# A change to a kernel

A Trainium2 kernel in Tile. Each change is traced through the code before it is run; then its result is given, and at the end why.

## The reference

~~~python
import jax, jax.numpy as jnp
from jax import lax
import numpy as np
D_MODEL = 1024
BATCH = 1
SEQ = 1024
DEPTH = 1
GLA_HEADS = 4
GLA_KEY_DIM = D_MODEL // 2
GLA_VALUE_DIM = D_MODEL
GLA_HEAD_K = GLA_KEY_DIM // GLA_HEADS
GLA_HEAD_V = GLA_VALUE_DIM // GLA_HEADS
GATE_RANK = 16
GATE_NORMALIZER = 16.0
CHUNK = 64
POOL_GROUPS = 4
POOL_WIDTH = D_MODEL // 2
POOL_GROUP_W = POOL_WIDTH // POOL_GROUPS
POOL_OUT_GROUP_W = D_MODEL // POOL_GROUPS
POOL_WINDOWS = (2, 4, 8, 16)
N_BRANCHES = 2
D_FF = -(-8 * D_MODEL // (3 * 256)) * 256
IN_WIDTH = 2 * GLA_KEY_DIM + 2 * GLA_VALUE_DIM + 2 * GATE_RANK + POOL_WIDTH + N_BRANCHES * D_MODEL
EPS = 1e-6
kernel_name = "bidir_gla_pool_hybrid_block"
def rmsnorm(x, g):
    xf = x.astype(jnp.float32)
    y = xf * lax.rsqrt(jnp.mean(xf * xf, axis=-1, keepdims=True) + EPS)
    return (y * g.astype(jnp.float32)).astype(x.dtype)
def gla_chunked(q, k, v, log_a, include_diag):
    bsz, heads, length, dk = q.shape
    dv = v.shape[-1]
    n = length // CHUNK
    q = q.reshape(bsz, heads, n, CHUNK, dk).astype(jnp.float32)
    k = k.reshape(bsz, heads, n, CHUNK, dk).astype(jnp.float32)
    v = v.reshape(bsz, heads, n, CHUNK, dv).astype(jnp.float32)
    b = jnp.cumsum(log_a.reshape(bsz, heads, n, CHUNK, dk).astype(jnp.float32), axis=3)
    b_last = b[:, :, :, -1:, :]
    q_e = q * jnp.exp(b)
    k_e = k * jnp.exp(-b)
    k_d = k * jnp.exp(b_last - b)
    mask = jnp.tril(jnp.ones((CHUNK, CHUNK), dtype=bool), 0 if include_diag else -1)
    scores = jnp.einsum('bhncd,bhnsd->bhncs', q_e, k_e)
    scores = jnp.where(mask, scores, 0.0)
    o_intra = jnp.einsum('bhncs,bhnse->bhnce', scores, v)
    kv = jnp.einsum('bhnsd,bhnse->bhnde', k_d, v)
    decay = jnp.exp(b_last[:, :, :, 0, :])
    def step(state, inp):
        kv_n, dec_n = inp
        return dec_n[..., None] * state + kv_n, state
    s0 = jnp.zeros((bsz, heads, dk, dv), jnp.float32)
    _, s_in = lax.scan(step, s0, (jnp.moveaxis(kv, 2, 0), jnp.moveaxis(decay, 2, 0)))
    s_in = jnp.moveaxis(s_in, 0, 2)
    o_inter = jnp.einsum('bhncd,bhnde->bhnce', q_e, s_in)
    return (o_intra + o_inter).reshape(bsz, heads, length, dv)
def to_heads(t, heads):
    bsz, length, width = t.shape
    return t.reshape(bsz, length, heads, width // heads).transpose(0, 2, 1, 3)
def multiscale_pool(u):
    bsz, length, _ = u.shape
    ug = u.reshape(bsz, length, POOL_GROUPS, POOL_GROUP_W).astype(jnp.float32)
    cs = jnp.concatenate([jnp.zeros((bsz, 1, POOL_GROUPS, POOL_GROUP_W), jnp.float32),
                          jnp.cumsum(ug, axis=1)], axis=1)
    pos = jnp.arange(length)[:, None]
    win = jnp.array(POOL_WINDOWS, dtype=jnp.int32)[None, :]
    lo = jnp.clip(pos - win // 2, 0, length)
    hi = jnp.clip(pos + win - win // 2, 0, length)
    gi = jnp.arange(POOL_GROUPS)[None, :]
    window_sum = cs[:, hi, gi] - cs[:, lo, gi]
    count = (hi - lo).astype(jnp.float32)[None, :, :, None]
    return window_sum / count - ug
def setup_inputs(seed: int = 0) -> dict:
    key = jax.random.key(seed)
    ks = jax.random.split(key, 16)
    def nrm(k, shape, scale):
        return jax.random.normal(k, shape, jnp.float32) * scale
    return {
        'x': nrm(ks[0], (BATCH, SEQ, D_MODEL), 1.0),
        'norm_mix': 1.0 + nrm(ks[1], (DEPTH, D_MODEL), 0.05),
        'w_in': nrm(ks[2], (DEPTH, D_MODEL, IN_WIDTH), D_MODEL ** -0.5),
        'w_decay_up_fwd': nrm(ks[3], (DEPTH, GATE_RANK, GLA_KEY_DIM), GATE_RANK ** -0.5),
        'b_decay_fwd': nrm(ks[4], (DEPTH, GLA_KEY_DIM), 0.1),
        'w_decay_up_bwd': nrm(ks[5], (DEPTH, GATE_RANK, GLA_KEY_DIM), GATE_RANK ** -0.5),
        'b_decay_bwd': nrm(ks[6], (DEPTH, GLA_KEY_DIM), 0.1),
        'gla_norm': 1.0 + nrm(ks[7], (DEPTH, GLA_VALUE_DIM), 0.05),
        'w_branch_gla': nrm(ks[8], (DEPTH, GLA_VALUE_DIM, D_MODEL), GLA_VALUE_DIM ** -0.5),
        'w_pool_group': nrm(ks[9], (DEPTH, POOL_GROUPS, POOL_GROUP_W, POOL_OUT_GROUP_W), POOL_GROUP_W ** -0.5),
        'pool_scale': 1.0 + nrm(ks[10], (DEPTH, D_MODEL), 0.05),
        'w_out': nrm(ks[11], (DEPTH, D_MODEL, D_MODEL), D_MODEL ** -0.5),
        'norm_ffn': 1.0 + nrm(ks[12], (DEPTH, D_MODEL), 0.05),
        'w_ffn_in': nrm(ks[13], (DEPTH, D_MODEL, 2 * D_FF), D_MODEL ** -0.5),
        'w_ffn_out': nrm(ks[14], (DEPTH, D_FF, D_MODEL), D_FF ** -0.5),
        'norm_final': 1.0 + nrm(ks[15], (D_MODEL,), 0.05),
    }
def reference(x, norm_mix, w_in, w_decay_up_fwd, b_decay_fwd, w_decay_up_bwd, b_decay_bwd,
              gla_norm, w_branch_gla, w_pool_group, pool_scale, w_out, norm_ffn,
              w_ffn_in, w_ffn_out, norm_final):
    bsz, length, _ = x.shape
    split_sizes = [GLA_KEY_DIM, GLA_KEY_DIM, GLA_VALUE_DIM, GLA_VALUE_DIM, GATE_RANK, GATE_RANK,
                   POOL_WIDTH, D_MODEL, D_MODEL]
    split_points = [int(p) for p in np.cumsum(split_sizes)[:-1]]
    for l in range(DEPTH):
        h = rmsnorm(x, norm_mix[l])
        proj = h @ w_in[l]
        q, k, v, r, lr_f, lr_b, u, g_a, g_b = jnp.split(proj, split_points, axis=-1)
        log_a_f = jax.nn.log_sigmoid((lr_f @ w_decay_up_fwd[l] + b_decay_fwd[l]).astype(jnp.float32)) / GATE_NORMALIZER
        log_a_b = jax.nn.log_sigmoid((lr_b @ w_decay_up_bwd[l] + b_decay_bwd[l]).astype(jnp.float32)) / GATE_NORMALIZER
        qh = to_heads(q, GLA_HEADS) * (GLA_HEAD_K ** -0.5)
        kh = to_heads(k, GLA_HEADS)
        vh = to_heads(v, GLA_HEADS)
        af = to_heads(log_a_f, GLA_HEADS)
        ab = to_heads(log_a_b, GLA_HEADS)
        o_fwd = gla_chunked(qh, kh, vh, af, include_diag=True)
        o_bwd = jnp.flip(gla_chunked(jnp.flip(qh, 2), jnp.flip(kh, 2), jnp.flip(vh, 2), jnp.flip(ab, 2),
                                     include_diag=False), 2)
        o = o_fwd + o_bwd
        o = o * lax.rsqrt(jnp.mean(o * o, axis=-1, keepdims=True) + EPS)
        o = o.transpose(0, 2, 1, 3).reshape(bsz, length, GLA_VALUE_DIM) * gla_norm[l].astype(jnp.float32)
        o = (o * jax.nn.silu(r.astype(jnp.float32))).astype(x.dtype)
        y_a = o @ w_branch_gla[l]
        pooled = multiscale_pool(u)
        y_b = jnp.einsum('blgc,gcd->blgd', pooled, w_pool_group[l]).reshape(bsz, length, D_MODEL)
        y_b = (y_b * pool_scale[l]).astype(x.dtype)
        merged = jax.nn.sigmoid(g_a) * y_a + jax.nn.sigmoid(g_b) * y_b
        x = x + merged @ w_out[l]
        h2 = rmsnorm(x, norm_ffn[l])
        gate, up = jnp.split(h2 @ w_ffn_in[l], 2, axis=-1)
        x = x + (jax.nn.silu(gate) * up) @ w_ffn_out[l]
    return rmsnorm(x, norm_final)
_drawn_inputs = setup_inputs
def setup_inputs(seed=0):
    import zlib
    import numpy as np
    out = dict(_drawn_inputs(seed))
    spreads = {}
    factors = {'b_decay_fwd': 5.826,
     'b_decay_bwd': 5.618,
     'gla_norm': 3.698,
     'pool_scale': 3.761,
     'norm_ffn': 3.266}
    for name, (base, spread) in spreads.items():
        noise = np.random.default_rng([zlib.crc32(name.encode()), seed]).standard_normal(out[name].shape)
        drawn = base * np.exp(spread * noise) if base else spread * noise
        out[name] = __import__('jax').numpy.asarray(drawn.astype(out[name].dtype))
    for name, factor in factors.items():
        out[name] = (out[name] * factor).astype(out[name].dtype)
    return out
~~~

## The kernel

This version passes the check below. Parts that the changes do not touch are left out, as marked.

~~~python
from contextlib import ExitStack
from functools import partial
from itertools import chain, cycle
import concourse.bass as bass
import concourse.tile as tile
from concourse import mybir
from concourse.masks import make_identity
from concourse._compat import with_exitstack
F32 = mybir.dt.float32
F32R = mybir.dt.float32r
BF16 = mybir.dt.bfloat16
U8 = mybir.dt.uint8
AF = mybir.ActivationFunctionType
ALU = mybir.AluOpType
P = 128
D = 1024
SEQ = 1024
KT = D // P
NT = SEQ // P
HALF = 512
HEADS = 4
DK = 128
DV = 256
# ... lines 24 to 32 left out
Q0, K0, V0, R0 = 0, 512, 1024, 2048
# ... lines 34 to 40 left out
PUT = 3
POOLING = 1.75
SLOTS = 39
MM_BANKS = 3
# ... lines 45 to 65 left out
):
    nc = tc.nc
    x, out = x[0], out[0]
    w_in, w_branch, w_out = w_in[0], w_branch_gla[0], w_out[0]
# ... lines 70 to 72 left out
    wts = ctx.enter_context(tc.tile_pool(name="wts", bufs=6))
    tmp = ctx.enter_context(tc.tile_pool(name="tmp", bufs=5))
    small = ctx.enter_context(tc.tile_pool(name="small", bufs=5))
    ps_mm = ctx.enter_context(tc.tile_pool(name="ps_mm", bufs=MM_BANKS, space=bass.MemoryType.PSUM))
    ps_g = ctx.enter_context(tc.tile_pool(name="ps_g", bufs=8 - MM_BANKS, space=bass.MemoryType.PSUM))
    dram = ctx.enter_context(tc.tile_pool(name="dram", bufs=1, space=bass.MemoryType.DRAM))
    ctx.enter_context(tc.manual_schedule())
    count = [0]
    def name(s):
        count[0] += 1
        return f"{s}_{count[0]}"
    def slot(dtype=F32, shape=(2, HALF), s="slot"):
        return slots.tile([P, *shape], dtype, tag="slot", name=name(s))
    def t2(width=HALF, dtype=F32, s="t"):
        return tmp.tile([P, width], dtype, tag="t2", name=name(s), padded_shape=[P, HALF + 2 * PAD])
# ... lines 88 to 91 left out
    def bank(pool, s="ps"):
        return pool.tile([P, HALF], F32, tag=pool.name, name=name(s))
    def as_f32(ap):
        return ap.bitcast(F32)
    ident = const.tile([P, P], F32, tag="ident", name="ident")
    make_identity(nc, ident)
    keepf = tmp.tile([P, HALF], F32, tag="t2", name="keepf", padded_shape=[P, HALF + 2 * PAD])
# ... lines 99 to 118 left out
    side, aside = [], []
    pending, credit = [], [0.0]
    put_off = []
    def soon(delay, *steps):
        put_off.extend([delay, step] for step in steps)
    def settle():
        while put_off:
            put_off.pop(0)[1]()
# ... lines 127 to 152 left out
    def begin(gen, delay=0.0):
        side.append([gen, delay])
    def finish_side():
        while side:
            for _ in side[0][0]:
                pass
            side.pop(0)
    def split_to(hi, lo, src, eng=nc.vector):
        nc.scalar.copy(hi, src)
        eng.tensor_tensor(lo, src, as_f32(hi), op=ALU.subtract)
    def load(src, kts, c0, width):
        per = min(HALF // width, kts)
        tiles = []
        for k0 in range(0, kts, per):
            raw = wts.tile([P, per, width], F32, tag="raw", name=name("raw"), bufs=4)
# ... lines 168 to 173 left out
    class Weights:
# ... lines 175 to 179 left out
        def split(self, raw):
            hi = wts.tile(list(raw.shape), F32R, tag="wh", name=name("wh"))[:, :, :]
            lo = wts.tile(list(raw.shape), F32R, tag="wl", name=name("wl"))[:, :, :]
            split_to(hi, lo, raw[:, :, :], nc.gpsimd if hT.tiles else nc.vector)
            self.parts.append((hi, lo))
        def finish(self):
            while len(self.parts) < len(self.todo):
# ... lines 187 to 198 stand in the diff
        if src is not None:
            loaded.append(load(*src))
    def prepare():
        if not loaded:
            fetch()
        if loaded:
            ready.append(Weights(loaded.pop(0)))
            credit[0] = -2.0
    def take(ahead=True):
        if not ready:
            prepare()
        w = ready.pop(0)
        w.finish()
# ... lines 212 to 218 stand in the diff
    def mm3(ps, a, b, first, last, onto=False):
        products(ps, a, b, first, last, onto)
        pump(ps.shape[-1] / HALF)
    class Activations:
        def __init__(self, s):
            self.s, self.tiles = s, {}
        def pair(self, kp, half):
            if (kp, half) not in self.tiles:
                self.tiles[kp, half] = (slot(F32R, s=self.s + "h"), slot(F32R, s=self.s + "l"))
            return self.tiles[kp, half]
        def __call__(self, k, half):
            return tuple(t[:, k % 2, :] for t in self.pair(k // 2, half))
    def tokens(pair, t):
        return tuple(p[:, (t % 4) * P : (t % 4 + 1) * P] for p in pair)
    def feature_major(w, act, half, kts=KT):
        ps = bank(next(mm_banks))
        for k in range(kts):
            mm3(ps[:, :], w(k), act(k, half), k == 0, k == kts - 1)
        return ps
# ... lines 238 to 253 left out
    def gain_and_split(ps, kp, t0, act, gain):
# ... lines 255 to 257 left out
        for k, (src, g) in zip(both, srcs):
            nc.scalar.activation(act(k, t0 // 4)[0][:, c], src, AF.Copy, scale=g)
        for k, (src, g) in zip(both, srcs):
            hi, lo = act(k, t0 // 4)
# ... lines 262 to 264 left out
    def to_features(xn, t0, act, gain):
        for kp in range(KT // 2):
            ps = bank(ps_g, "tr")
            for i in range(2):
                transpose_tile(ps, xn[i], i, kp)
            gain_and_split(ps, kp, t0, act, gain)
            yield 1
    xt = [slot(shape=(D,), s="x") for _ in range(4)]
    xn = [slot(shape=(D,), s="xn") for _ in range(4)]
    vec_rows = [(norm_mix, 8), (norm_ffn, 8), (gla_norm, 8), (pool_scale, 8), (b_decay_fwd, 4), (b_decay_bwd, 4)]
    n_rows = sum(n for _, n in vec_rows)
    rows = tmp.tile([n_rows, P], F32, tag="t2", name="rows")
    uraw = slot(F32, (HEADS, 2, DK), "uraw")
    lraw = slot(F32, (KT, 2 * RANK), "lraw")
    def load_x(t):
        nc.sync.dma_start(xt[t % 4][:, :], x[t * P : (t + 1) * P, :])
    def load_rows(at, v, n):
        nc.sync.dma_start(rows[at : at + n, :], v[0].rearrange("(j p) -> j p", p=P))
# ... lines 283 to 294 stand in the diff
    nc.gpsimd.memset(uraw[:, :, :, :], 0.0)
    hT = Activations("h")
    def norm_x(t):
        rs = norm_scale(xt[t % 4][:, :], xn[t % 4], "n1")
        scale_by(xn[t % 4], xt[t % 4][:, :], rs)
        if t + 4 < NT:
            load_x(t + 4)
    def norms(t0):
# ... lines 303 to 313 stand in the diff
        for i in range(2):
            raw = lraw[:, 4 * i : 4 * i + 4, :]
            nc.scalar.copy(lw[i][:, :, :3, :], raw.unsqueeze(2).broadcast_to([P, 4, 3, 2 * RANK]))
# ... lines 317 to 325 stand in the diff
    cols = const.tile([P, n_rows], F32, tag="cols", name="cols")
    nc.vector.tensor_copy(cols[:, :], vps[:, :n_rows])
    g_mix, g_ffn, g_gla, g_pool = (cols[:, 8 * i : 8 * i + 8] for i in range(4))
    b_dec = (cols[:, 32:36], cols[:, 36:40])
    norm_x(1)
    trs = [bank(ps_g, "tr") for _ in range(KT // 2)]
# ... lines 332 to 363 stand in the diff
                    ps[:, :], lw[k // 4][:, k % 4, :, :].rearrange("p a r -> p (a r)"), hT(k, half)[i],
                    start=k == 0 and i == 0, stop=k == KT - 1 and i == 1,
                )
            pump(2 / 3)
        nc.scalar.copy(lrT[:, half, :], ps[:, :])
        nc.vector.tensor_tensor(lrT[64:96, half, :], ps[64:96, :], as_f32(lrT[64:96, half, :]), op=ALU.subtract)
    deferred = []
    def later(dst, src):
        deferred.append((dst, src))
    def flush(eng=nc.sync):
        while deferred:
            eng.dma_start(*deferred.pop(0))
    UP = (1, 6, 7, 4)
    FIRST = (1, 2, 5)
    add = partial(nc.vector.tensor_tensor, op=ALU.add)
    sub = partial(nc.vector.tensor_tensor, op=ALU.subtract)
    psub = partial(nc.gpsimd.tensor_tensor, op=ALU.subtract)
    padd = partial(nc.gpsimd.tensor_tensor, op=ALU.add)
    s_out = {p: dram.tile([P, 4, HALF], F32, name=f"s_out{p}") for p in (3, 5, 6, 7)}
    t_wo = {p: dram.tile([P, 4, HALF], F32, name=f"t_wo{p}") for p in (4, 5, 6, 7)}
# ... lines 384 to 392 stand in the diff
                nc.sync.dma_start(t, src)
        yield loads, None, None
        for _ in range(2):
            yield None, None, None
    def rows_of(w, k, left=False):
        raw = [slot(s="wsum") for _ in range(2)]
# ... lines 399 to 402 left out
    def branch_jobs(k):
        (x11, x12, x21, x22), loads = rows_of(w_branch, k, True)
        yield from loads
        for op, dst, a, b, p in (
            (padd, x22, x21, x22, 5), (psub, x21, x11, x21, 7), (psub, x11, x22, x11, 6), (psub, x12, x12, x11, 3)
        ):
            yield partial(op, dst, a, b), None, s_out[p][:, k, :]
    def output_jobs(k):
        (b11, b12, b21, b22), loads = rows_of(w_out, k)
        yield from loads
        for dst, a, b, p in ((b11, b12, b11, 5), (b12, b22, b12, 7), (b22, b22, b11, 6), (b21, b21, b22, 4)):
            yield partial(psub, dst, a, b), None, t_wo[p][:, k, :]
    def unit_jobs(n):
        raw = [slot(F32, (KT, P), "fraw")[:, :, :] for _ in range(2)]
        a11, a12, a21, a22 = (t[:, 4 * j : 4 * j + 4, :].rearrange("p k c -> p (k c)") for t in raw for j in range(2))
        yield from loading(
            [w_ffn_in[:, c0 : c0 + P].rearrange("(k p) c -> p k c", p=P) for c0 in (f_order[n] * P, D_FF + f_order[n] * P)], raw
        )
        for op, p, src in (
            (None, 4, a22), (None, 1, a11), (None, 2, a12), (partial(padd, a22, a21, a22), 5, a22),
            (partial(psub, a21, a11, a21), 7, a21), (partial(psub, a11, a22, a11), 6, a11),
            (partial(psub, a12, a12, a11), 3, a12),
# ... lines 425 to 451 stand in the diff
        return [slot(F32R, s=s)[:, :, :] for s in ("trh", "trl")]
    def beside(jobs, every, put, lag):
        casts, differ = [None] * lag, None
        puts = [[] for _ in range(put)]
        while True:
            job = next(jobs, None)
            if not any((job, *casts, differ, *puts)):
                return
            for pair in puts.pop(0):
                nc.sync.dma_start(*pair)
            puts.append([])
            if differ:
                src, (hi, lo), dst = differ
                nc.vector.tensor_tensor(lo, src, as_f32(hi), op=ALU.subtract)
# ... lines 466 to 472 stand in the diff
                parts = parts_for(src)
                nc.scalar.copy(parts[0], src)
                differ = src, parts, dst
            casts.append(None)
            if job:
                op, src, dst = job
# ... lines 479 to 482 left out
                elif dst is not None:
                    puts[-1].append((dst, op.args[0]))
            yield every
    def prepare_beside(jobs, every, put=PUT, lag=1):
        aside.append([beside(chain(*jobs), every, put, lag), every])
    def finish_beside():
        while aside:
# ... lines 490 to 510 stand in the diff
            z = bank(ps_g, "z")
            nc.tensor.matmul(z[:, :], up[:, h, d, :], lrT[:, half, :], start=True, stop=True)
            bias = b_dec[d][:, h : h + 1]
            la = t2(s="la")
            nc.vector.tensor_scalar(la[:, :], z[:, :], bias, 0.0, op0=ALU.add, op1=ALU.min)
# ... lines 516 to 529 left out
        def decay(half, d):
# ... lines 531 to 540 left out
            else:
                nc.vector.memset(cs[:, 0:1], 0.0)
                nc.vector.tensor_tensor_scan(
                    cs[:, 1:], la[:, : HALF - 1], cy[:, 1:], 0.0, op0=ALU.add, op1=ALU.mult
                )
                nc.vector.tensor_tensor(tot[:, :], cs3[:, :, SUB - 1], la3[:, :, SUB - 1], op=ALU.add)
            first = cs.rearrange("p (n a c) -> p n a c", a=2, c=SUB)[:, :, 0, :]
            tot2 = tot.rearrange("p (n a) -> p n a", a=2)
# ... lines 549 to 554 stand in the diff
            nc.scalar.activation(e_q[:, d, :], cs[:, :], AF.Exp, scale=sign)
            nc.scalar.activation(cs[:, :], cs[:, :], AF.Exp, scale=-sign)
# ... lines 557 to 562 stand in the diff
            nc.gpsimd.tensor_tensor(e_q[:, d, :], e_q[:, d, :], q[:, half, :], op=ALU.mult)
            nc.gpsimd.tensor_tensor(f[:, 8:], f2[:, :, 0], f2[:, :, 1], op=ALU.mult)
        def factor(n, d, which):
            f = fac[n // 4, d]
# ... lines 567 to 573 left out
        def transposed_keys(half, d):
            kp = bank(ps_g, "kp")
            for i in range(4):
                nc.tensor.transpose(kp[:, i * P : (i + 1) * P], chunk_of(ke, 4 * half + i, d), ident[:, :])
            kt = slot(F32R, s="kt")
# ... lines 579 to 595 left out
        def scores(half):
# ... lines 597 to 604 left out
            hi, lo = (t2(dtype=F32R, s="p")[:, :] for _ in range(2))
            nc.vector.copy_predicated(sc[1][:, :], keep.rearrange("p n c -> p (n c)"), sc[0][:, :])
            split_to(hi, lo, sc[1][:, :])
            return hi, lo
        decay(1, 1)
        yield HOLD
        exponentials(1, 1)
        decay(0, 1)
# ... lines 613 to 618 stand in the diff
        apply_decay(0, 1)
        yield HOLD - 2
        exponentials(0, 0)
        kts = {(1, 1): transposed_keys(1, 1)}
        yield 1.5
# ... lines 624 to 631 stand in the diff
        sb = [slot(shape=(4, DV), s="sb") for _ in range(2)]
        old = None
        for n in range(NT - 1, 0, -1):
# ... lines 635 to 686 left out
        def normalize():
# ... lines 688 to 690 left out
            if h < HEADS - 1:
                for half in range(2):
                    later(o_out[h][:, 4 * half : 4 * half + 4, :], o[half][:, :, :])
        unscaled.append(normalize)
        if h == HEADS - 1:
            unscaled.pop()()
    o_out = [dram.tile([P, NT, DV], F32, name=f"o_out{h}") for h in range(HEADS - 1)]
    def load_o(h):
# ... lines 699 to 715 stand in the diff
            self.raw, self.w, self.cols = [], w, list(cols)
        def load(self):
            if self.cols:
                c0 = self.cols.pop(0)
                raw = slot(F32, (KT, P), "fraw")
                nc.sync.dma_start(raw[:, :, :], self.w[:, c0 : c0 + P].rearrange("(k p) c -> p k c", p=P))
                self.raw.append(raw)
        def block(self, i, j):
            return self.raw[i][:, 4 * j : 4 * j + 4, :]
        def combined(self, a, b, op):
            s = wts.tile([P, 4, P], F32, tag="raw", name=name("fs"), bufs=4)[:, :, :]
# ... lines 727 to 743 left out
        def step(self, p):
            src = self.source(p)
            hi = wts.tile([P, 4, P], F32R, tag="wh", name=name("wh"))[:, :, :]
            lo = wts.tile([P, 4, P], F32R, tag="wl", name=name("wl"))[:, :, :]
            split_to(hi, lo, src, nc.gpsimd)
            self.parts[p] = hi, lo
# ... lines 750 to 757 left out
    class Ahead:
        def __init__(self, units, sequence):
            self.units, self.coming = units, list(sequence)
        def step(self):
            if not self.coming:
                return False
            n, p = self.coming.pop(0)
            self.units[n].step(p)
            if self.coming:
                n, p = self.coming[0]
                self.units[n].source(p)
            return True
# ... lines 770 to 781 left out
    ob_out = {(i, half): dram.tile([P, 4, HALF], F32, name=f"ob_out{i}{half}") for i in range(2) for half in range(2)}
    gate_units = [(U0 + 2 * i * P, U0 + (2 * i + 1) * P) for i in range(2)]
    gate_units += [(c0 + 2 * i * P, c0 + (2 * i + 1) * P) for c0 in (GA0, GB0) for i in range(KT // 2)]
    gunits = [Unit(w_in, cols) for cols in gate_units]
# ... lines 786 to 795 stand in the diff
                tp[:, i * P : (i + 1) * P],
# ... lines 797 to 846 stand in the diff
    def pooled(g, u, hi, lo):
        width = WINDOWS[g]
        n = HALF + 2 * PAD
        for half in range(2):
            s = t2(n, s="ws")
            nc.vector.tensor_tensor(s[:, 1:n], u[half][:, : n - 1], u[half][:, 1:n], op=ALU.add)
            yield 1
            lo_p, hi_p, step = 1, n, 1
            while 2 * step < width:
# ... lines 856 to 861 left out
                s, step = a, 2 * step
# ... lines 863 to 880 left out
    def line_make():
        n = len(made)
        if n < len(line):
            while len(loads) <= n:
                line_load()
            while len(begun_sums) <= n:
                line_sums()
            made.append(line[n][2](loads[n]))
    def weight_load(src):
# ... lines 890 to 903 stand in the diff
        nc.scalar.copy(hi, src)
        soon(2, partial(nc.vector.tensor_tensor, lo, src, as_f32(hi), op=ALU.subtract))
        return [(hi[:, k, :], lo[:, k, :]) for k in range(2)]
# ... lines 907 to 914 left out
    def branch_sum(p, c):
        b11, b12, b21, b22 = (ob[i, j][c][:, :, :] for i in range(2) for j in range(2))
# ... lines 917 to 924 left out
    def branch_piece(p, c):
# ... lines 926 to 930 left out
        def sums():
            if p in (6, 7, 4):
                branch_sum(p, c)
        def make(raw):
            b = {1: ob[0, 0], 2: ob[1, 0], 3: ob[1, 1], 4: ob[1, 0], 5: ob[0, 0], 6: t2s, 7: ob[0, 1]}[p][c]
            right = data_split(b)
# ... lines 937 to 943 left out
    def merged_piece(p, c):
# ... lines 945 to 949 left out
        def sums():
            def block(i, j):
                return merged[i, j][c][:, :, :]
# ... lines 953 to 968 left out
        while g not in stored and side:
# ... lines 970 to 1004 left out
    class Gates:
# ... lines 1006 to 1013 left out
        def run(self, p):
# ... lines 1015 to 1018 left out
            part = {1: (0, 0), 6: (0, 1), 5: (1, 1)}.get(p)
# ... lines 1020 to 1052 left out
    mm_banks = cycle([ps_mm] * MM_BANKS + [ps_g] * (8 - MM_BANKS))
    for _ in range(AHEAD - 2):
# ... lines 1055 to 1058 left out
    for n, run in enumerate(gate_runs):
# ... lines 1060 to 1069 left out
        for at, (of, p) in enumerate(run):
# ... lines 1071 to 1092 left out
            elif last and at == 2:
                line_load()
                line_load()
                load_block(0, 1)
# ... lines 1097 to 1104 stand in the diff
            before(p)
            if p in first:
                banks[p in up] = [bank(pool) for pool in pools_of(p)]
            sums = banks[p in up]
            for c in range(2):
                n = base + 2 * at + c
# ... lines 1111 to 1133 left out
        for src, tiles in zip((sa_out, yb_out), gates[i, j]):
# ... lines 1135 to 1139 left out
    def merge(i, j, m, ps, s):
        if m == 0:
            merged[j, i] = [slot(s="mg") for _ in range(2)]
        dst = quarter(merged[j, i], m)
        sa, yb = (quarter(t, m) for t in gates[i, j])
        at = dst if (i, j) == (1, 1) else ps
# ... lines 1146 to 1148 left out
        nc.vector.tensor_tensor(at, ps, sa, op=ALU.mult)
# ... lines 1150 to 1168 left out
    xn = [None] * NT
# ... lines 1170 to 1172 left out
    class ReadyUnit(Unit):
# ... lines 1174 to 1177 left out
        def step(self, p):
            hi = wts.tile([P, 4, P], F32R, tag="wh", name=name("wh"))[:, :, :]
            lo = wts.tile([P, 4, P], F32R, tag="wl", name=name("wl"))[:, :, :]
            for i, t in enumerate((hi, lo)):
                nc.sync.dma_start(as_f32(t), u_out[self.n][p][:, i, :].rearrange("p (k c) -> p k c", k=4))
            self.parts[p] = hi, lo
# ... lines 1184 to 1193 left out
        hi, lo = slot(F32R, s="gh"), slot(F32R, s="gl")
        split_b.setdefault(p, []).append((hi, lo))
        nc.scalar.copy(hi[:, :, :], src)
    def low_block(p, i, src, eng=nc.vector):
        hi, lo = split_b[p][i]
# ... lines 1199 to 1204 left out
        def block(i, j, c):
            return blocks[i, j][c][:, :, :]
# ... lines 1207 to 1347 left out
        for p, src in ((1, a11), (6, s12[:, 1, :]), (2, a12), (5, s12[:, 0, :]), (3, s34[:, 1, :]), (7, s34[:, 0, :]), (4, a22)):
# ... lines 1349 to 1395 left out
        for src, eng in zip(loaded_pieces[n], (nc.vector, nc.gpsimd)):
# ... lines 1397 to 1403 left out
    early = {1: "l", 2: "l", 3: "s", 4: "l", 5: "s", 6: "ls"}
# ... lines 1405 to 1413 left out
        for at, (of, p) in enumerate(run):
# ... lines 1415 to 1443 left out
        x2.append(slot(shape=(D,), s="x2"))
# ... lines 1445 to 1476 left out
        half, j = {1: (0, 0), 2: (0, 0), 6: (0, 1), 5: (1, 1), 7: (1, 1), 3: (0, 1), 4: (1, 0)}[p]
# ... lines 1478 to 1496 left out
    for at, p in enumerate(OUT_ORDER):
# ... lines 1498 to 1500 left out
        sums = banks[p in UP]
# ... lines 1502 to 1528 left out
def kernel(**inputs):
# ... lines 1530 to 1536 left out
    for name in _INS:
        a = _np.ascontiguousarray(inputs[name])
        arrays[f"in_{name}_dram"] = a
        args.append(nc.dram_tensor(f"in_{name}_dram", a.shape, _mybir.dt.from_np(a.dtype), kind="ExternalInput").ap())
    for i, (shape, dtype) in enumerate(_OUTS):
        dt = _mybir.dt.from_np(_np.dtype(dtype))
        args.append(nc.dram_tensor(f"out_{i}_dram", shape, dt, kind="ExternalOutput").ap())
# ... lines 1544 to 1548 left out
~~~

## The check

Each version is built for the chip and then run in the instruction-level simulator with its race detector on. The run must end, and the outputs must be finite and agree with the reference within bounds. A version can fail by a data race, a semaphore race, a deadlock, NaN or inf, wrong values, a read of memory that it has not written, or a refusal by the build. The simulator fills memory that was never written with NaN and refuses most reads of bytes that still belong to an earlier tile. Tile gives a tile its slot at its first write; tiles of one tag take their slots in the order in which the code first writes them, while other ready work may be reordered; a deadlock over slots is found when the kernel is built.

## Change 1, to the kernel above

~~~diff
--- before.py
+++ after.py
@@ -187,12 +187,13 @@
                 pending.pop(0)()
         def __call__(self, k):
             return tuple(t[:, k % self.per, :] for t in self.parts[k // self.per])
-    order = []
-    for h in range(HEADS):
-        cols_of = [(Q0 + h * DK, DK), (K0 + h * DK, DK), (V0 + h * DV, DV)]
-        order += [(w_in, KT, *c) for c in (cols_of if h else cols_of[2:] + cols_of[:2])]
-    order += [(w_in, KT, R0 + j * P, P) for j in range(KT)]
-    order = iter(order)
+    def qk_columns(h):
+        return [(w_in, KT, Q0 + h * DK, DK), (w_in, KT, K0 + h * DK, DK)]
+    def r_columns(*js):
+        return [(w_in, KT, R0 + j * P, P) for j in js]
+    order = iter(
+        qk_columns(0) + qk_columns(1) + qk_columns(2) + r_columns(0, 1, 2) + qk_columns(3) + r_columns(3, 4, 5, 6, 7)
+    )
     loaded, ready = [], []
     def fetch():
         src = next(order, None)
@@ -212,7 +213,7 @@
         if ahead:
             prepare()
         return w
-    mm_banks = cycle([ps_mm])
+    mm_banks = cycle([ps_g])
     def products(ps, a, b, first=True, last=True, onto=False):
         for n, (i, j) in enumerate(((0, 0), (0, 1), (1, 0))):
             nc.tensor.matmul(ps, a[i], b[j], start=first and n == 0, stop=last and n == 2, skip_group_check=onto)
@@ -283,12 +284,22 @@
     def load_up(i, d, w):
         r = 2 * RANK * i + RANK * d
         nc.sync.dma_start(uraw[r : r + RANK, :, d, :], w[0].rearrange("r (h c) -> r h c", h=HEADS))
+    w_v = w_in[:, V0 : V0 + D]
+    wv = {}
+    def chunk(w, k_half, c_half, c):
+        k0 = (4 * k_half + 2 * c) * P
+        return w[k0 : k0 + 2 * P, c_half * HALF : (c_half + 1) * HALF].rearrange("(k p) c -> p k c", p=P)
+    def load_wv(i, j):
+        wv[i, j] = [slot(s="wv") for _ in range(2)]
+        for c in range(2):
+            nc.sync.dma_start(wv[i, j][c][:, :, :], chunk(w_v, j, i, c))
     load_x(0)
     load_rows(0, *vec_rows[0])
     load_x(1)
     for i in range(1, len(vec_rows)):
         load_rows(sum(n for _, n in vec_rows[:i]), *vec_rows[i])
-    fetch()
+    load_wv(0, 0)
+    load_wv(0, 1)
     for t in (2, 3):
         load_x(t)
     nc.sync.dma_start(lraw[:, :, :], w_in[:, LR0:U0].rearrange("(k p) c -> p k c", p=P))
@@ -303,11 +314,23 @@
         for t in (t0, t0 + 1):
             norm_x(t)
             yield 2
-    def values(w, v, t):
-        ps = bank(ps_mm)
-        for kt in range(KT):
-            mm3(ps[:, :DV], tokens(hT(kt, t // 4), t), w(kt), kt == 0, kt == KT - 1)
-        split_to(*(part[:, t % 4, :] for part in v[t // 4]), ps[:, :DV])
+    def weight_row(src, eng=nc.gpsimd):
+        hi = wts.tile([P, HALF], F32R, tag="wh", name=name("wh"))
+        lo = wts.tile([P, HALF], F32R, tag="wl", name=name("wl"))
+        split_to(hi[:, :], lo[:, :], src, eng)
+        return hi[:, :], lo[:, :]
+    def weight_split(raw):
+        return [weight_row(raw[:, k, :]) for k in range(2)]
+    v_out = [[dram.tile([P, NT, HALF], F32, name=f"v_out{i}{n}") for n in range(2)] for i in range(2)]
+    t_out_h = {p: dram.tile([P, 2, 2, 2, HALF], F32, name=f"t_h{p}") for p in (4, 5, 6, 7)}
+    U = {}
+    def early(p, t, w):
+        ps = U.setdefault(t, bank(U_BANKS[t])) if p == 1 else bank(ps_g)
+        for k in range(4):
+            mm3(ps[:, :], tokens(hT(k + 4 * (p == 2), 0), t), w[k], k == 0, k == 3)
+        return ps
+    U_BANKS = [ps_mm] * 3 + [ps_g]
+    X_BANKS = [ps_g] * 4
     lw = [wts.tile([P, 4, 4, 2 * RANK], F32R, tag="wh", name=name("lw")) for _ in range(2)]
     up = slot(F32R, (HEADS, 2, DK), "up")
     def low_rank_weights():
@@ -317,9 +340,6 @@
             nc.vector.tensor_tensor(lw[i][:, :, 3, :], raw, as_f32(lw[i][:, :, 0, :]), op=ALU.subtract)
         nc.scalar.copy(up[:, :, :, :], uraw[:, :, :, :])
         nc.vector.tensor_tensor(up[32:64], uraw[32:64], as_f32(up[32:64]), op=ALU.subtract)
-    def value_slots():
-        return [(slot(F32R, (4, DV), "vh"), slot(F32R, (4, DV), "vl")) for _ in range(2)]
-    v = value_slots()
     norm_x(0)
     vps = bank(ps_g, "vps")
     nc.tensor.transpose(vps[:, :n_rows], rows[:, :], ident[:n_rows, :n_rows])
@@ -332,32 +352,51 @@
     for t in range(2):
         for kp, ps in enumerate(trs):
             transpose_tile(ps, xn[t], t, kp)
-    prepare()
+    w1, w2 = [], []
     for kp, ps in enumerate(trs):
-        pending.pop(0)()
+        w1.append(weight_row(wv[0, 0][kp // 2][:, kp % 2, :], nc.gpsimd if kp else nc.vector))
         gain_and_split(ps, kp, 0, hT, g_mix)
-    w = take(ahead=False)
+    for c, eng in enumerate((nc.vector, nc.gpsimd)):
+        hi, lo = (slot(F32R, s=s)[:, :, :] for s in ("wvh", "wvl"))
+        split_to(hi, lo, wv[0, 1][c][:, :, :], eng)
+        w2 += [(hi[:, k, :], lo[:, k, :]) for k in range(2)]
     norm_x(2)
     norm_x(3)
-    for t in range(0, NT, 2):
-        if t + 4 < NT:
-            begin(norms(t + 4), 1)
+    def first_block(t, p1, hi, lo):
+        ps = early(2, t, w2)[:, :]
+        m = t % 2
+        nc.vector.tensor_tensor(ps, ps, p1[:, m, :], op=ALU.add)
+        nc.scalar.copy(hi[:, m, :], ps)
+        nc.vector.tensor_tensor(lo[:, m, :], ps, as_f32(hi[:, m, :]), op=ALU.subtract)
+    def store_values(i, t0, hi, lo):
+        for n, part in enumerate((hi, lo)):
+            nc.sync.dma_start(v_out[i][n][:, t0 : t0 + 2, :], as_f32(part[:, :, :]))
+    for t in range(0, 4, 2):
         if t == 2:
+            begin(norms(6), 1)
+        p1 = slot(s="p1")
+        for m in range(2):
+            ps = early(1, t + m, w1)
+            nc.scalar.copy(p1[:, m, :], ps[:, :])
+        finish_side()
+        begin(to_features(xn[(t + 2) % 4 :], t + 2, hT, g_mix), 3 if t == 0 else 1)
+        if t == 0:
+            begin(norms(4))
+        else:
             for d, w_up in enumerate((w_decay_up_fwd, w_decay_up_bwd)):
                 for i in range(4):
                     load_up(i, d, w_up)
-        values(w, v, t)
+            load_wv(1, 0)
+            load_wv(1, 1)
+        hi, lo = slot(F32R, s="vh"), slot(F32R, s="vl")
+        for m in range(2):
+            first_block(t + m, p1, hi, lo)
         finish_side()
-        if t + 2 < NT:
-            begin(to_features(xn[(t + 2) % 4 :], t + 2, hT, g_mix), 0.5)
-        values(w, v, t + 1)
-        finish_side()
-        if t == 4:
-            low_rank_weights()
-    prepare()
+        soon(2, partial(store_values, 0, t, hi, lo))
+    low_rank_weights()
     lrT = slot(F32R, (2, HALF), "lrT")
-    for half in range(2):
-        ps = bank(ps_mm)
+    def low_rank(half):
+        ps = bank(ps_g)
         for k in range(KT):
             for i in range(2):
                 nc.tensor.matmul(
@@ -384,9 +423,6 @@
     READY = 2
     f_order = [f for q in range(PAIRS) for f in (q, q + PAIRS)]
     u_out = [{p: dram.tile([P, 2, HALF], F32, name=f"u_out{n}_{p}") for p in range(1, 8)} for n in range(READY)]
-    def chunk(w, k_half, c_half, c):
-        k0 = (4 * k_half + 2 * c) * P
-        return w[k0 : k0 + 2 * P, c_half * HALF : (c_half + 1) * HALF].rearrange("(k p) c -> p k c", p=P)
     def loading(srcs, tiles):
         def loads():
             for t, src in zip(tiles, srcs):
@@ -425,27 +461,47 @@
         ):
             yield op, src, u_out[n][p]
     right = {}
-    def feature_jobs(c):
-        def restored(i, j):
+    def feature_jobs():
+        def restored(i, j, c):
             hi, lo = (as_f32(t[:, :, :]) for t in hT.pair(2 * i + c, j))
             whole = slot(s="hs")[:, :, :]
             return whole, (partial(add, whole, hi, lo), None, None)
         def diff(dst, a, b, p=None):
             return partial(sub, dst, a, b), p and dst, p
-        b12, job = restored(0, 1)
-        yield job
-        b11, job = restored(0, 0)
-        yield job
-        yield diff(b11, b12, b11)
-        b22, job = restored(1, 1)
-        yield job
-        yield diff(b12, b22, b12)
-        yield diff(b22, b22, b11, 6)
-        yield None, b12, 7
-        yield None, b11, 5
-        b21, job = restored(1, 0)
-        yield job
-        yield diff(b21, b21, b22, 4)
+        def block(i, j, c):
+            return wv[i, j][c][:, :, :]
+        def pause(n):
+            for _ in range(n):
+                yield None, None, None
+        t1, t3, t2_, t4 = ([None] * 2 for _ in range(4))
+        for c in range(2):
+            yield partial(add, block(1, 1, c), block(1, 0, c), block(1, 1, c)), None, None
+        for c in range(2):
+            t3[c], job = restored(0, 1, c)
+            yield job
+            t1[c], job = restored(0, 0, c)
+            yield job
+            yield diff(t1[c], t3[c], t1[c], 5)
+        for c in range(2):
+            yield partial(sub, block(1, 0, c), block(0, 0, c), block(1, 0, c)), None, None
+            yield partial(sub, block(0, 0, c), block(1, 1, c), block(0, 0, c)), None, None
+            yield partial(sub, block(0, 1, c), block(0, 1, c), block(0, 0, c)), None, None
+        yield from pause(8)
+        for c in range(2):
+            t2_[c], job = restored(1, 1, c)
+            yield job
+            yield diff(t3[c], t2_[c], t3[c])
+            yield diff(t2_[c], t2_[c], t1[c], 6)
+        for c in range(2):
+            t4[c], job = restored(1, 0, c)
+            yield job
+            yield diff(t4[c], t4[c], t2_[c])
+        yield from pause(6)
+        for c in range(2):
+            yield None, t3[c], 7
+        yield from pause(8)
+        for c in range(2):
+            yield None, t4[c], 4
     def parts_for(src):
         if len(src.shape) == 2:
             return [t2(dtype=F32R, s=s)[:, :] for s in ("uph", "upl")]
@@ -466,7 +522,9 @@
                 if len(src.shape) == 2:
                     puts[-1] += [(dst[:, i, :], as_f32(t)) for i, t in enumerate((hi, lo))]
                 else:
-                    right.setdefault(dst, []).append((hi, lo))
+                    c = len(right.setdefault(dst, []))
+                    right[dst].append((hi, lo))
+                    puts[-1] += [(t_out_h[dst][:, c, i], as_f32(t)) for i, t in enumerate((hi, lo))]
             differ, cast = None, casts.pop(0)
             if cast:
                 src, dst = cast
@@ -490,21 +548,37 @@
             for _ in aside[0][0]:
                 pass
             aside.pop(0)
-    v_heads, o_heads, unscaled = {}, {}, []
+    v_heads, o_heads, unscaled, values_out = {}, {}, [], set()
+    def load_values(h):
+        v_heads[h] = {}
+        for half in (1, 0):
+            parts = [slot(F32R, (4, DV), s) for s in ("vh", "vl")]
+            for n, t in enumerate(parts):
+                nc.sync.dma_start(
+                    as_f32(t[:, :, :]),
+                    v_out[h // 2][n][:, 4 * half : 4 * half + 4, (h % 2) * DV : (h % 2 + 1) * DV],
+                )
+            v_heads[h][half] = parts
     HOLD, SCORES = 4.4, 6
-    def project_qk():
-        q = slot(s="q")
-        k = slot(s="k")
-        for dst, scale in ((q, DK**-0.5), (k, 1.0)):
-            w = take()
-            for half in range(2):
-                ps = feature_major(w, hT, half)
-                nc.scalar.activation(dst[:, half, :], ps[:, :], AF.Copy, scale=scale)
+    def project_qk(before=None):
+        q, k = slot(s="q"), slot(s="k")
+        halves = [(half, dst, scale) for half in range(2) for dst, scale in ((q, DK**-0.5), (k, 1.0))]
+        if before:
+            ws = take(), take(False)
+        else:
+            halves.sort(key=lambda x: x[2])
+        for n, (half, dst, scale) in enumerate(halves):
+            if before:
+                if n % 2 == 0:
+                    before(half)
+                w = ws[n % 2]
+            elif n % 2 == 0:
+                w = take()
+            ps = feature_major(w, hT, half)
+            nc.scalar.activation(dst[:, half, :], ps[:, :], AF.Copy, scale=scale)
         return q, k
     def attention(h, q, k):
-        qe = [slot(s="qe") for _ in range(2)]
-        ke = [slot(s="ke") for _ in range(2)]
-        fac = {}
+        qe, ke, fac = {}, {}, {}
         runs = ((1, 1), (0, 1), (0, 0), (1, 0))
         zs, las = {}, {}
         for half, d in runs:
@@ -549,6 +623,8 @@
             nc.vector.tensor_tensor(first, first, tot2[:, :, 0:1].broadcast_to([P, 4, SUB]), op=ALU.subtract)
             totals[half, d] = tot
         def exponentials(half, d):
+            if half not in qe:
+                qe[half] = slot(s="qe")
             cs, tot, e_q = zs[half, d], totals[half, d], qe[half]
             f = vec(12, "fac")
             sign = INV_NORMALIZER if d == 0 else -INV_NORMALIZER
@@ -557,6 +633,8 @@
             nc.scalar.activation(f[:, :8], tot[:, :], AF.Exp, scale=INV_NORMALIZER)
             fac[half, d] = f
         def apply_decay(half, d):
+            if half not in ke:
+                ke[half] = slot(s="ke")
             f, e_q, e_k = fac[half, d], qe[half], ke[half]
             f2 = f[:, :8].rearrange("p (n a) -> p n a", a=2)
             nc.vector.tensor_tensor(e_k[:, d, :], zs[half, d][:, :], k[:, half, :], op=ALU.mult)
@@ -613,6 +691,9 @@
         yield 2
         apply_decay(1, 1)
         yield HOLD - 2
+        while h // 2 not in values_out:
+            yield 0.5
+        load_values(h)
         exponentials(0, 1)
         decay(0, 0)
         yield 2
@@ -624,8 +705,6 @@
         apply_decay(0, 0)
         decay(1, 0)
         yield HOLD
-        while h not in v_heads:
-            yield 0.5
         v = v_heads[h]
         def value(n):
             return tuple(part[:, n % 4, :] for part in v[n // 4])
@@ -699,17 +778,93 @@
         o_heads[h] = [slot(shape=(4, DV), s="ol") for _ in range(2)]
         for half in range(2):
             nc.sync.dma_start(o_heads[h][half][:, :, :], o_out[h][:, 4 * half : 4 * half + 4, :])
-    for h in range(HEADS):
-        qk = project_qk()
-        begin(attention(h, *qk))
-        if h == 0:
-            prepare_beside(map(branch_jobs, range(4)), 6)
-        if h > 0:
-            v = value_slots()
-            w = take()
-            for t in range(NT):
-                values(w, v, t)
-        v_heads[h] = v
+    def first_qk(half):
+        if half == 0:
+            begin(to_features(xn[2:], 6, hT, g_mix), 2)
+        else:
+            finish_side()
+            prepare_beside([feature_jobs()], 1.5, 6)
+        low_rank(half)
+    qk = [project_qk(first_qk)]
+    VALUES = (5, 3, 6, 7, 4)
+    VALUE_W = {5: (1, 1), 3: (0, 1), 6: (0, 0), 7: (1, 0), 4: (1, 1)}
+    split_v = []
+    def next_values():
+        n = len(split_v)
+        if n < 2 * len(VALUES):
+            split_v.append(weight_split(wv[VALUE_W[VALUES[n // 2]]][n % 2]))
+    def out_values(i, half, m, ps, s=None):
+        hi, lo = v_parts[i, half][m // 2]
+        m2 = m % 2
+        if s is not None:
+            add(lo[:, m2, :], ps, s[:, m2, :])
+            ps = lo[:, m2, :]
+        nc.scalar.copy(hi[:, m2, :], ps)
+        def low():
+            nc.vector.tensor_tensor(lo.bitcast(F32R)[:, m2, :] if s is not None else lo[:, m2, :], ps, as_f32(hi[:, m2, :]), op=ALU.subtract)
+        soon(1.5, low)
+        if m2:
+            soon(5, partial(store_values, i, 4 * half + m - 1, hi, lo))
+        if m == 3 and (i, half) in ((0, 1), (1, 0)):
+            soon(5, partial(values_out.add, i))
+    v_parts, v_sums = {}, {}
+    x_banks = None
+    for at, p in enumerate(VALUES):
+        if p == 5:
+            x_banks = [bank(pool) for pool in X_BANKS]
+        elif p == 6:
+            begin(attention(0, *qk[0]))
+        sums = x_banks if p in (5, 3) else [U[m] for m in range(4)]
+        for c in range(2):
+            n = 2 * at + c
+            while len(split_v) <= n:
+                next_values()
+            if p == 3 and c == 1:
+                load_wv(1, 1)
+            next_values()
+            while p in right and len(right[p]) <= c or p not in right and p != 3:
+                next(aside[0][0])
+            data = hT.pair(2 + c, 1) if p == 3 else right[p][c]
+            for m in range(4):
+                for k in range(2):
+                    mm3(
+                        sums[m][:, :], tuple(t[:, k, m * P : (m + 1) * P] for t in data), split_v[n][k],
+                        c == 0 and k == 0 and p == 5, c == 1 and k == 1, p != 5,
+                    )
+                if c == 0:
+                    continue
+                ps = sums[m][:, :]
+                if p in (5, 3):
+                    if m % 2 == 0:
+                        v_sums.setdefault(p, []).append(slot(s="vs"))
+                    nc.scalar.copy(v_sums[p][m // 2][:, m % 2, :], ps)
+                    continue
+                i, half, s = {6: (0, 1, 3), 7: (1, 1, 5), 4: (1, 0, None)}[p]
+                if m % 2 == 0:
+                    lo = v_sums[s][m // 2] if s else slot(F32R, s="vl")
+                    v_parts.setdefault((i, half), []).append((slot(F32R, s="vh"), lo))
+                out_values(i, half, m, ps, s and v_sums[s][m // 2])
+    settle()
+    finish_beside()
+    right.clear()
+    mm_banks = cycle([ps_mm])
+    prepare_beside(map(branch_jobs, range(4)), 6)
+    r_out = [dram.tile([P, 2, HALF], F32, name=f"r_out{j}") for j in range(KT)]
+    def project_r(j):
+        w = take()
+        r = slot(s="r")
+        for half in range(2):
+            ps = feature_major(w, hT, half)
+            if half == 0:
+                flush()
+            nc.scalar.copy(r[:, half, :], ps[:, :])
+        later(r_out[j], r[:, :, :])
+    for h in range(1, HEADS):
+        q, k = project_qk()
+        begin(attention(h, q, k))
+        if h == 2:
+            for j in range(3):
+                project_r(j)
     class Unit:
         def __init__(self, w, cols):
             self.parts, self.srcs = {}, {}
@@ -786,10 +941,8 @@
     gate_runs = [run_of(n, 0) for n in range(len(gate_units))]
     gate_runs[-1] = last_run(len(gate_units) - 1)
     gates_ahead = Ahead(gunits, chain(*(steps_of(n, n == len(gate_units) - 1) for n in range(len(gate_units)))))
-    raw_r, oT = [], {}
-    def gated(j, half, src):
-        sr = t2(s="sr")
-        nc.scalar.activation(sr[:, :], src, AF.Silu)
+    oT = {}
+    def gated(j, half, r):
         tp = bank(ps_g, "tp")
         for i in range(4):
             nc.tensor.transpose(
@@ -797,50 +950,55 @@
                 o_heads[j // 2][half][:, i, (j % 2) * P : (j % 2 + 1) * P], ident[:, :],
             )
         if j // 2 not in oT:
-            oT[j // 2] = [slot(s="o") for _ in range(2)], []
-        tiles, there = oT[j // 2]
+            oT[j // 2] = [slot(s="o") for _ in range(2)]
         nc.vector.scalar_tensor_tensor(
-            tiles[half][:, j % 2, :], tp[:, :], g_gla[:, j : j + 1], sr[:, :], op0=ALU.mult, op1=ALU.mult
+            oT[j // 2][half][:, j % 2, :], tp[:, :], g_gla[:, j : j + 1], r[:, half, :], op0=ALU.mult, op1=ALU.mult
         )
-        there.append((j, half))
-        if len(there) == 4:
-            c = j // 2 % 2
-            for half, t in enumerate(tiles):
-                later(ob_out[j // 4, half][:, 2 * c : 2 * c + 2, :], t[:, :, :])
-    def put_by():
-        if raw_r:
-            gated(*raw_r.pop(0))
-    BY = 3
-    sums_begun = False
-    for j in range(KT):
-        if 2 <= j <= 4:
-            load_o(j - 2)
-        w = take()
+    def gating():
+        there = {}
+        def bring(j):
+            if j % 2 == 0 and j // 2 not in o_heads:
+                load_o(j // 2)
+            there[j] = slot(s="rl")
+            nc.sync.dma_start(there[j][:, :, :], r_out[j])
+        flush()
+        order = (0, 1, 2, 3, 4, 5, 6, 7)
+        for j in order[:2]:
+            bring(j)
+        yield 2
+        for n, j in enumerate(order):
+            r = there.pop(j)
+            nc.scalar.activation(r[:, :, :], r[:, :, :], AF.Silu)
+            if n + 2 < KT:
+                bring(order[n + 2])
+            for half in range(2):
+                gated(j, half, r)
+                yield 1
+            if j % 2:
+                c = j // 2 % 2
+                for half, t in enumerate(oT.pop(j // 2)):
+                    soon(3, partial(nc.sync.dma_start, ob_out[j // 4, half][:, 2 * c : 2 * c + 2, :], t[:, :, :]))
+    def load_right(p):
+        right[p] = []
+        for c in range(2):
+            parts = [slot(F32R, s=s)[:, :, :] for s in ("trh", "trl")]
+            for i, t in enumerate(parts):
+                nc.sync.dma_start(as_f32(t), t_out_h[p][:, c, i])
+            right[p].append(parts)
+    for j in range(3, KT):
+        project_r(j)
         if j == 6:
             for _ in range(2):
                 gunits[0].load()
-        if j == 7:
+            finish_beside()
+            begin(gating())
+        elif j == 7:
             gates_ahead.step()
-        if j < BY:
-            whole_r = slot(s="r")
-        for half in range(2):
-            if j >= BY and not sums_begun and (j > BY or not side):
-                finish_side()
-                finish_beside()
-                prepare_beside([feature_jobs(0), feature_jobs(1)], 2.3)
-                sums_begun = True
-            ps = feature_major(w, hT, half)
-            if half == 0:
-                flush()
-            if j < BY:
-                nc.scalar.copy(whole_r[:, half, :], ps[:, :])
-                raw_r.append((j, half, whole_r[:, half, :]))
-            else:
-                put_by()
-                gated(j, half, ps[:, :])
-            if j == KT - 1 and half == 0:
-                gates_ahead.step()
-    finish_beside()
+            gates_ahead.step()
+    while len(side) > 1:
+        next(side[0][0], None) is None and side.pop(0)
+    for p in (5, 6, 7, 4):
+        load_right(p)
     for p, i, half in ((1, 0, 0), (2, 1, 0), (3, 1, 1)):
         right[p] = [hT.pair(2 * i + c, half) for c in range(2)]
     sa_out, yb_out = (dram.tile([P, 2, KT, HALF], F32, name=n) for n in ("sa_out", "yb_out"))
@@ -890,14 +1048,6 @@
         raw = slot(s="wraw")
         nc.sync.dma_start(raw[:, :, :], src)
         return raw
-    def weight_split(raw):
-        parts = []
-        for k in range(2):
-            hi = wts.tile([P, HALF], F32R, tag="wh", name=name("wh"))
-            lo = wts.tile([P, HALF], F32R, tag="wl", name=name("wl"))
-            split_to(hi[:, :], lo[:, :], raw[:, k, :], nc.gpsimd)
-            parts.append((hi[:, :], lo[:, :]))
-        return parts
     def data_split(src):
         hi, lo = (slot(F32R, s=s)[:, :, :] for s in ("dh", "dl"))
         src = src[:, :, :]
@@ -1097,8 +1247,6 @@
                 load_block(1, 1)
     finish_late()
     flush()
-    U_BANKS = [ps_mm] * 3 + [ps_g]
-    X_BANKS = [ps_g] * 4
     def project(base, products, collect, before, amid=None, first=FIRST, up=UP, pools_of=lambda p: U_BANKS if p == 1 else X_BANKS):
         banks = {}
         for at, p in enumerate(products):
~~~

### Trace

**Step 1. The hunks in order.**
- `order`: now q/k columns and r columns only; V leaves the `load` path.
- `mm_banks`: first cycle moves from `ps_mm` to `ps_g`.
- Loads: `w_v`, `chunk`, `load_wv` add tag "slot" tiles of `[P,2,512]`.
- `values` gives way to `weight_row`, `weight_split` (tags wh/wl), DRAM `v_out` and `t_out_h`, and `early` with `U`.
- Start: `w1`, `w2`, `first_block`, `store_values`; `low_rank(half)` becomes a function.
- `feature_jobs`: now also sums the V weights in place; `beside` also puts to `t_out_h`.
- Attention: `load_values`, `values_out`, lazy `qe`/`ke`.
- Value products 5,3,6,7,4 in `U` and `x_banks`; `project_r` to `r_out`.
- `gating` generator, `load_right`; old definitions removed.

**Step 2. Order of weight columns.** `order` holds qk0, qk1, qk2, r0-2, qk3, r3-7. The takes are two in `project_qk(first_qk)`, two at h=1, two at h=2, then `project_r(0..2)`, two at h=3, then `project_r(3..7)`. With `before=None` the stable sort by scale puts q halves 0,1 and then k halves 0,1, so `n % 2 == 0` takes the q weight, then the k weight. The sequences agree.

**Step 3. Algebra.** Let A be tokens × features and B the V weights. `load_wv(i,j)` gives wv[0,0]=B11, wv[0,1]=B21, wv[1,0]=B12, wv[1,1]=B22. The jobs make E=B12+B22 in (1,1), B11−B12 in (1,0), E−B11 in (0,0) and B21+B11−E in (0,1). The left sides are 5: A21−A11; 3: A22 (`hT.pair(2 + c, 1)`); 6: A22−A21+A11; 7: A22−A21; 4: A12−A22+A21−A11.
- Output (0,1) = P1+P6+P5+P3. The E terms cancel and leave A21·B11+A22·B21.
- Output (1,1) = P1+P6+P7+P5 = A21·B12+A22·B22.
- Output (1,0) = P1+P6+P7+P4, with (1,1) reloaded as B22, = A11·B12+A12·B22.

`v_sums[3]` is copied from `x_banks` after P5+P3 and `v_sums[5]` after P5 alone. All quadrants are right.

**Step 4. Is a weight split before its in-place sum is issued?** The adds into (1,1) are jobs 1-2 and the last one into (0,1) is job 14. Jobs begin in `first_qk(1)`; `low_rank(1)` pumps 8·2/3 and the two `feature_major` calls pump 16, about 21 units at 1.5 each, so near 14 jobs. The split for n=2 comes at the start of n=1, after 8 further `mm3`, and needs job 11. The n=3 split needs job 14. The margin is several jobs, though the body of `pump` is left out. The reload at `p == 3 and c == 1` comes after job 13, the last job that reads old (1,1), and binds new tiles.

**Step 5. PSUM in the early part.** `early(1, t)` writes U[0..2] in `ps_mm` and U[3] in `ps_g`. Other `ps_g` users rotate over the remaining four. `mm_banks` is `ps_g` until the V products end, so nothing printed asks `ps_mm` for a fourth. At p=5, `x_banks` takes the four; with U[3] that is five of five. Does anything need a bank during 5 and 3? `finish_side()` ended the transposes before; `attention(0)` begins at p=6, after the last `x_banks` copy in program order. The feature jobs use no PSUM. Attention then has four banks until U[3] is last read in product 4; its bank holding is partly left out.

**Step 6. Accumulation bits.** Does P6 onto U add? U's last first matmul was `k == 0` of `early(1)`. As the Trainium skill's PSUM page states, bits stay set until another `first_mm` in that bank, and ScalarE reads do not alter them. No tile shares those banks. `first` is `c == 0 and k == 0 and p == 5`, so P3 adds onto P5. `first_block` has one PSUM tensor input and one SBUF input, legal for VectorE.

**Step 7. Tokens and features.** For t=0, tokens 0,1 are already transposed; features 2,3 are begun and finished, and `norms(4)` refills xn[0], xn[1]. For t=2, `norms(6)` refills xn[2], xn[3], then features 4,5 come from xn[0:]. `first_qk(0)` begins features 6,7 from `xn[2:]` and half 1 calls `finish_side()` before `low_rank(1)`. Every half-1 read follows its write.

**Step 8. wts tags.** `w1` holds 4 wh and dies before `low_rank_weights` writes 2. q and k weights take 4 more: 6 of 6. `take(False)` prepares no third. Split V rows need 2+2 afterwards. It fits.

**Step 9. `out_values` aliasing.** `lo` is the `v_sums` tile; the add is elementwise in place, then `hi` copies it, then `low` subtracts into its F32R view. A delay of 1.5 precedes the store's 5. `values_out.add` is queued behind the store; (0,0) was stored earlier; i=1 is released at product 4, after (1,1). `settle()` empties the rest. No `finish_side` can spin on `values_out`, since none runs between p=6 and `settle()`.

**Step 10. Slots, 39.** During t=2: xn 4, uraw, lraw, wv 8, w2 4, hT 16, p1 1, two vh/vl pairs 4, total 39 once `norms(6)` has freed xt. During product 3: hT 16, q, k, up, lrT, wv 6, right[6] 4, t2/t3/t4 6, vs 2, total 38. During product 6 `right[7]` comes near 39, with casts spaced by `pause`. The exact interleave needs the unseen `pump`, so this is tight rather than shown broken.

**Step 11. Late part.** `load_right` takes 16, hT's three used blocks 12, fraw 2, head 3's o 2: 32. `gating` wants ol 2+2, rl 3 and at least o 2: at least 41 if it starts only then and nothing else dies. `gates_ahead` and gate products may free fraw or not; those lines are left out. If gating begins earlier, during `project_r(7)`, it meets fewer. This stays an open risk of a slot deadlock.

**Step 12. `r_out[7]`.** It is deferred by `later` after `project_r(7)`. If gating started during j=7, its own `flush()` precedes that; `bring(7)` is at n=5, about 12 units on. Flushes in the gate loop are left out. If attention 3 is still queued, gating's `flush()` covers it. Open, but narrow.

**Step 13. Names.** `def early` is rebound to a dict much later, after its last call. `chunk`, `U_BANKS`, `X_BANKS` and `weight_split` are defined before use. `t_out_h[dst][:, c, i]` is `[P,2,512]` on write and read.

**Step 14. Weighing.** Algebra, order, bits and weight tags close on printed lines. What remains is slot pressure around gating and product 6, ranked first as a build deadlock, then the `r_out[7]` put. The riskiest new access is the in-place wv sum against its split, closed by the job count in step 4. The forecast is a pass, with deadlock as the main alternative.

Verdict before the run: it passes the check (chance of passing: 66 in 100).

### Result

The version produced NaN or inf.

~~~text
NonfiniteError: r_out7_1427 has 131072 nan elements, 100%
~~~

## Trying a fix

Step 12 found it: `r_out7` is all NaN, 131072 = 128·2·512 elements, because `bring(7)` reads it before its deferred put. The change began `gating` at j = 6; its only `flush()` can precede `later` for `r_out[7]`. The repair makes the read wait for that put.

~~~diff
--- before.py
+++ after.py
@@ -955,4 +955,5 @@
             oT[j // 2][half][:, j % 2, :], tp[:, :], g_gla[:, j : j + 1], r[:, half, :], op0=ALU.mult, op1=ALU.mult
         )
+    r_there = []
     def gating():
         there = {}
@@ -971,4 +972,6 @@
             nc.scalar.activation(r[:, :, :], r[:, :, :], AF.Silu)
             if n + 2 < KT:
+                while order[n + 2] == KT - 1 and not r_there:
+                    yield 1
                 bring(order[n + 2])
             for half in range(2):
@@ -994,4 +997,6 @@
             begin(gating())
         elif j == 7:
+            flush()
+            r_there.append(j)
             gates_ahead.step()
             gates_ahead.step()
~~~

The put of `r_out[7]` now comes directly after `project_r(7)`, and `bring(7)` cannot come before it. The other r tiles are put before `gating` starts or by its own `flush()`. No printed `finish_side` falls between the start of `gating` and the flag, so the wait ends. Gating may stall for a few units, which moves slot use slightly; with the tight count of step 11, that is the main remaining risk. Chance of passing: 83 in 100.

The patched version passed the check.

The run confirms that `r_out[7]` is now stored before it is read, and that step 11's slot risk did not come about; the patched version was not run on a chip. The patch cures the fault and keeps the round trip through DRAM. `gating` may idle at n = 5 until `project_r(7)` has ended. The `flush()` and the wait were not tested apart.

## Why change 1 failed

A DRAM tile's load depends only on a write issued before it in program order; a put still waiting in `deferred` is no write yet. That follows from the code's issue order, and the simulator's NaN fill shows it. Before the change no r tile went through DRAM: `gated` took it from `raw_r` or straight from PSUM.

A chip would be harmed (not run): the load would take whatever that DRAM held.

The trace in hindsight. Step 12 stood at the fault and left it as "Open, but narrow". Its "about 12 units on" was never set against the 16 units that `project_r(7)` pumps. It was also not asked which printed flush falls between `later` for j = 7 and the load: the one in `project_r` comes at half 0, too early, and gating's runs once. The remark that gating's flush covers a still-queued attention 3 holds only if that attention outlasts the whole call. Nothing printed ensures this.

Step 14 ranked slot deadlock first. Both the failing and the patched version were built and ran, so step 11's sum of 41 slots caused no deadlock. Step 14 did list the `r_out[7]` put, but second, and the forecast was still a pass although that put had no closing line. It also called the in-place wv sum the riskiest new access; the access that failed was the read of `r_out[7]`.

To carry over. When a change sends a tile through DRAM with a deferred put and a generator reads it back, find for the last index the flush that lies between queuing the put and issuing the load. Compare the generator's yields up to that load with the units pumped before the put is queued.
